# A change to a kernel

A Trainium2 kernel in Tile for eight cores. Each change is traced through the code before it is run; then its result is given, and at the end why.

## The inputs

From the reference program:

~~~python
D_MODEL = 1024
BATCH = 1
SEQ = 2048
DEPTH = 1
GRID_W = 64
MEM_TOKENS = 256
MLSTM_HEADS = 4
MLSTM_QK_DIM = 64
MLSTM_V_DIM = 128
MLSTM_CHUNK = 64
MLSTM_CONV = 5
NA_HEADS = 8
NA_HEAD_DIM = 32
NA_WIN_ROWS = 8
NA_WIN_COLS = 16
MEM_HEADS = 4
MEM_HEAD_DIM = 64
N_BRANCH = 3
D_FF = 4 * D_MODEL
EPS = 1e-6
MLSTM_QK_W = MLSTM_HEADS * MLSTM_QK_DIM
MLSTM_V_W = MLSTM_HEADS * MLSTM_V_DIM
NA_W = NA_HEADS * NA_HEAD_DIM
MEM_W = MEM_HEADS * MEM_HEAD_DIM
IN_SPLITS = (2 * MLSTM_QK_W, MLSTM_V_W, MLSTM_V_W, 2 * MLSTM_HEADS, 2 * MLSTM_HEADS,
             3 * NA_W, MEM_W, N_BRANCH * D_MODEL)
D_IN = sum(IN_SPLITS)
kernel_name = 'hybrid_mlstm_natten_memxattn_block'
_drawn_inputs = setup_float32
def setup_float32(seed: int = 0) -> dict:
    key = jax.random.key(0)
    ks = jax.random.split(key, 24)
    nrm = lambda k, shape, scale: jax.random.normal(k, shape, jnp.float32) * scale
    gain = lambda k, shape: 1.0 + 0.1 * jax.random.normal(k, shape, jnp.float32)
    L = DEPTH
    f_bias = (jnp.linspace(3.0, 6.0, MLSTM_HEADS, dtype=jnp.float32)[None, None, :]
              + nrm(ks[8], (L, 2, MLSTM_HEADS), 0.1))
    return {
        'x': nrm(ks[0], (BATCH, SEQ, D_MODEL), 1.0),
        'mem': nrm(ks[1], (BATCH, MEM_TOKENS, D_MODEL), 1.0),
        'g_mix': gain(ks[2], (L, D_MODEL)),
        'w_in': nrm(ks[3], (L, D_MODEL, D_IN), D_MODEL ** -0.5),
        'conv_w': nrm(ks[4], (L, MLSTM_CONV, 2 * MLSTM_QK_W), MLSTM_CONV ** -0.5),
        'conv_b': nrm(ks[5], (L, 2 * MLSTM_QK_W), 0.02),
        'b_igate': nrm(ks[6], (L, 2, MLSTM_HEADS), 0.1),
        'b_fgate': f_bias,
        'g_mlstm': gain(ks[7], (L, MLSTM_V_W)),
        'w_proj_mlstm': nrm(ks[9], (L, MLSTM_V_W, D_MODEL), MLSTM_V_W ** -0.5),
        'g_na_q': gain(ks[10], (L, NA_HEAD_DIM)),
        'g_na_k': gain(ks[11], (L, NA_HEAD_DIM)),
        'rpb': nrm(ks[12], (L, NA_HEADS, 2 * NA_WIN_ROWS - 1, 2 * NA_WIN_COLS - 1), 0.1),
        'w_proj_na': nrm(ks[13], (L, NA_W, D_MODEL), NA_W ** -0.5),
        'g_mem': gain(ks[14], (L, D_MODEL)),
        'w_mem_kv': nrm(ks[15], (L, D_MODEL, 2 * MEM_W), D_MODEL ** -0.5),
        'g_mem_q': gain(ks[16], (L, MEM_HEAD_DIM)),
        'g_mem_k': gain(ks[17], (L, MEM_HEAD_DIM)),
        'w_proj_mem': nrm(ks[18], (L, MEM_W, D_MODEL), MEM_W ** -0.5),
        'w_out': nrm(ks[19], (L, D_MODEL, D_MODEL), D_MODEL ** -0.5),
        'g_ffn': gain(ks[20], (L, D_MODEL)),
        'w_up': nrm(ks[21], (L, D_MODEL, D_FF), D_MODEL ** -0.5),
        'w_down': nrm(ks[22], (L, D_FF, D_MODEL), D_FF ** -0.5),
    }
def setup_float32(seed=0):
    import zlib
    import numpy as np
    out = dict(_drawn_inputs(seed))
    spreads = {}
    factors = {'conv_b': 32.004,
     'b_igate': 64.0,
     'g_na_q': 6.629,
     'g_na_k': 6.582,
     'rpb': 28.737,
     'g_mem': 6.754,
     'g_mem_q': 8.0,
     'g_mem_k': 8.0,
     'g_mlstm': 7.255}
    for name, (base, spread) in spreads.items():
        noise = np.random.default_rng([zlib.crc32(name.encode()), seed]).standard_normal(out[name].shape)
        drawn = base * np.exp(spread * noise) if base else spread * noise
        out[name] = __import__('jax').numpy.asarray(drawn.astype(out[name].dtype))
    for name, factor in factors.items():
        out[name] = (out[name] * factor).astype(out[name].dtype)
    return out
def setup_inputs():
    return {k: jnp.asarray(v).astype(jnp.bfloat16) for k, v in setup_float32(0).items()}
~~~

## The kernel

This version passes the check below. Parts that the changes do not touch are left out, as marked.

~~~python
import heapq
import math
import concourse.bass as bass
from concourse import mybir
from concourse import dve_ops
BF = mybir.dt.bfloat16
F32 = mybir.dt.float32
AF = mybir.ActivationFunctionType
ALU = mybir.AluOpType
AX = mybir.AxisListType
CORES = [list(range(8))]
EPS = 1e-6
# ... lines 13 to 20 left out
    }
def kernel(tc, ins, outs):
    nc = tc.nc
    out = outs[0]
    V, S, P, T = nc.vector, nc.scalar, nc.gpsimd, nc.tensor
    w_in = ins["w_in"]
    pid = nc.sync.partition_id()
    hd = pid // 2
    import contextlib
    with contextlib.ExitStack() as es:
        cp = es.enter_context(tc.sbuf_pool(name="cst", bufs=1))
        wp = es.enter_context(tc.sbuf_pool(name="wp", bufs=5))
        ap_ = es.enter_context(tc.sbuf_pool(name="act", bufs=1))
        wk = es.enter_context(tc.sbuf_pool(name="wk", bufs=2))
        sm = es.enter_context(tc.sbuf_pool(name="sm", bufs=2))
        psM = es.enter_context(tc.psum_pool(name="psM", bufs=2))
        psF = es.enter_context(tc.psum_pool(name="psF", bufs=2))
        psS = es.enter_context(tc.psum_pool(name="psS", bufs=1))
        psT = es.enter_context(tc.psum_pool(name="psT", bufs=1))
        psV = es.enter_context(tc.psum_pool(name="psV", bufs=1))
        dr = es.enter_context(tc.tile_pool(name="dr", bufs=1, space=bass.MemoryType.DRAM))
        def f4(shape, dt, name):
            return ap_.tile(shape, dt, name=name, tag="f4", bufs=8)
        def m4(shape, dt, name):
            return ap_.tile(shape, dt, name=name, tag="m4", bufs=2)
        def s2(shape, dt, name):
            return ap_.tile(shape, dt, name=name, tag="s2", bufs=3)
        def t2(shape, dt, name):
            return wk.tile(shape, dt, name=name, tag="t2", bufs=5)
        def t2f(shape, dt, name):
            return wk.tile(shape, dt, name=name, tag="t2f", bufs=2)
        def t8(shape, dt, name):
            return ap_.tile(shape, dt, name=name, tag="t8", bufs=3)
        def mmt():
            return psM.tile([128, 512], F32, name="mm", tag="mm")
        def fmt():
            return psF.tile([128, 512], F32, name="fm", tag="fm")
        def tpm():
            return psM.tile([128, 1024], BF, name="tpm", tag="mm")
        def tpf():
            return psF.tile([128, 1024], BF, name="tpf", tag="fm")
        alt = [0]
        def lps():
            alt[0] ^= 1
            return mmt() if alt[0] else fmt()
        def after(inst, other):
            tc.add_manual_dep(inst.ins, other.ins.name, mybir.DependencyInfo(mybir.DependencyClass.Sync, mybir.DependencyReason.DATA), reason="order of loads")
        def wslot():
            return wp.tile([128, 4096], BF, name="w", tag="w")
        def gload(g, eng):
# ... lines 71 to 84 stand in the diff
        gmix = gload("g_mix", nc.scalar)
        nc.sync.dma_start(out=xo[:, 1, :], in_=ins["x"][0, 128:256, :])
        w16 = cp.tile([128, 8, 16], BF, name="w16")
        nc.sync.dma_start(out=w16[:], in_=w_in[0, :, 1536:1552].rearrange("(k p) c -> p k c", p=128))
        gbias = cp.tile([128, 16], BF, name="gbias")
        nc.sync.dma_start(out=gbias[:, 0:8], in_=ins["b_igate"][0:1].rearrange("o d h -> o (d h)").broadcast_to([128, 8]))
        nc.sync.dma_start(out=gbias[:, 8:16], in_=ins["b_fgate"][0:1].rearrange("o d h -> o (d h)").broadcast_to([128, 8]))
        wV = wload(512)
        wq0_ = t8([128, 8, 512], BF, "wq0")
        nc.sync.dma_start(out=wq0_[:], in_=w_in[0, :, 0:512].rearrange("(k p) c -> p k c", p=128))
        wq0 = wq0_[:].rearrange("p k (g h c) -> p k g h c", g=2, h=4)
        wQK = wslot()[:].rearrange("p (k h g c) -> p k h g c", k=8, h=4, g=2)
        for g in range(2):
            (V if g == 0 else P).tensor_copy(out=wQK[:, :, :, g, :], in_=wq0[:, :, g])
        wA = wload(1552)
        gqk = cp.tile([128, 2, 32], BF, name="gqk")
        nc.sync.dma_start(out=gqk[:, 0, :], in_=ins["g_na_q"][0:1, :].broadcast_to([128, 32]))
        nc.sync.dma_start(out=gqk[:, 1, :], in_=ins["g_na_k"][0:1, :].broadcast_to([128, 32]))
        wB = wload(2064)
        cw = cp.tile([128, 5], BF, name="cw")
        cbr = cp.tile([1, 128], BF, name="cbr")
        for i in range(2):
            nc.sync.dma_start(out=cw[64 * i:64 * i + 64, :], in_=ins["conv_w"][0, :, bass.ds(hd * 64 + 256 * i, 64)].rearrange("j c -> c j"), allow_slow_non_contiguous=True)
            nc.sync.dma_start(out=cbr[:, 64 * i:64 * i + 64], in_=ins["conv_b"][0:1, bass.ds(hd * 64 + 256 * i, 64)])
        zt = m4([64, 2112], BF, "zt")
        P.memset(zt[:], 0.0)
        D = dr.tile([64, 15, 192], BF, name="Dt")
        dv = D[:].rearrange("c r x -> c (r x)")
        nc.sync.dma_start(out=dv[:, 0:1440], in_=zt[:, 0:1440])
        nc.sync.dma_start(out=dv[:, 1440:2880], in_=zt[:, 0:1440])
        dfull = D[:]
        rp = ins["rpb"][0, 0]
        nc.sync.dma_start(
            out=bass.AP(dfull.tensor, dfull.offset + 48, [[2881, 64], [192, 15], [1, 31]]),
            in_=bass.AP(rp.tensor, rp.offset, [[0, 64], [31, 15], [1, 31]]))
        bm = cp.tile([128, 16, 64], BF, name="bm")
        V.memset(bm[:], 0.0)
        nc.sync.dma_start(out=bm[0:64, 0:15, :], in_=D[:, :, 63:127])
        mo = m4([128, 2, 1024], BF, "mo")
        nc.sync.dma_start(out=mo[:], in_=ins["mem"][0].rearrange("(a p) d -> p a d", p=128))
        gmem = gload("g_mem", nc.sync)
        gmq = cp.tile([128, 2, 64], BF, name="gmq")
        nc.sync.dma_start(out=gmq[:, 0, :], in_=ins["g_mem_q"][0:1, :].broadcast_to([128, 64]))
        nc.sync.dma_start(out=gmq[:, 1, :], in_=ins["g_mem_k"][0:1, :].broadcast_to([128, 64]))
        gml = cp.tile([128, 512], BF, name="gml")
        nc.sync.dma_start(out=gml[:], in_=ins["g_mlstm"][0:1, :].broadcast_to([128, 512]))
        idb = cp.tile([128, 128], BF, name="idb")
        idf = cp.tile([128, 128], F32, name="idf")
        triu = cp.tile([128, 128], F32, name="triu")
        tril = cp.tile([128, 128], F32, name="tril")
# ... lines 135 to 164 left out
        rmsnorm_T(xo, gmix, fin, t2, tpm)
# ... lines 166 to 221 left out
        for a in range(2):
            ps = mmt()
# ... lines 224 to 226 left out
            psq.append(ps)
# ... lines 228 to 233 left out
            for j in range(2):
                last_n = V.tensor_tensor(out=srcN[:, :, a, 32 * j:32 * j + 32], in0=sq3[:, 8 * j:8 * j + 8, :], in1=gqkf[:, j, :].unsqueeze(1).broadcast_to([128, 8, 32]), op=ALU.mult)
# ... lines 236 to 251 left out
        ones = cp.tile([1, 512], BF, name="ones")
        V.memset(ones[:], 1.0)
        dg = cp.tile([128, 5, 128], BF, name="dg")
        for j in range(5):
            V.tensor_scalar(out=dg[:, j, :], in0=idb[:], scalar1=cwf[:, j:j + 1], scalar2=None, op0=ALU.mult)
        zg = ap_.tile([128, 4, 16], F32, name="zg")
        zT = f4([128, 2052], BF, "zT")
        P.memset(zT[:, 0:2], 0.0)
        P.memset(zT[:, 2050:2052], 0.0)
        vx4 = mv(rM)
        def vx(c):
            return vx4[:, c // 2, c % 2, :]
        W = t8([128, 2, 2048], BF, "W")
        qT2 = f4([128, 2048], BF, "qT2")
        kT = f4([64, 2048], BF, "kT")
        kN = s2([128, 16, 64], BF, "kN")
        qw = f4([128, 2048], BF, "qw")
        vw = f4([128, 2, 16, 65], BF, "vw")
        st = f4([128, 16, 65], F32, "st")
        qnT = f4([32, 2048], BF, "qnT")
        knT = f4([32, 2048], BF, "knT")
        stb = ap_.tile([128, 2, 16, 65], BF, name="stb")
        P.memset(stb[64:128, 0], 0.0)
        P.memset(stb[0:64, 1], 0.0)
        aN = ap_.tile([128, 2, 16], F32, name="aN")
        bN = ap_.tile([128, 4, 16], F32, name="bN")
        ex = ap_.tile([128, 3, 2, 16], F32, name="ex")
        dec = ap_.tile([128, 16], F32, name="dec")
        Ad = dr.tile([2, 16, 128], F32, name="Ad")
        Wd = dr.tile([2, 16, 128], BF, name="Wd")
        hm = s2([128, 16, 64], BF, "hm")
        hmr = s2([128, 8, 128], BF, "hmr")
        hn_ = ap_.tile([128, 16, 32], BF, name="hna")
        hnr = ap_.tile([128, 8, 64], BF, name="hnr")
        og = ap_.tile([128, 2, 512], BF, name="og")
        tg = [ap_.tile([128, 8, 256], BF, name=f"tg{i}") for i in range(3)]
        hmemT = cp.tile([128, 2, 256], BF, name="hmemT")
        kraw = ap_.tile([128, 2, 256], F32, name="kraw")
        vmem = cp.tile([128, 2, 256], BF, name="vmem")
        pbuf = []
        for i in range(2):
            pe = ap_.tile([128, 640], BF, name=f"pe{i}")
            P.memset(pe[:, 576:640], 0.0)
            pbuf.append(pe)
        kmT = ap_.tile([128, 4, 256], BF, name="kmT", tag="s2x", bufs=3)
        qmT = [ap_.tile([128, 4, 256], BF, name=f"qmT{i}", tag="s2x", bufs=3) for i in range(2)]
        heap = []
        done = set()
        clock = [0.0]
        serial = [0]
# ... lines 302 to 378 stand in the diff
            V.tensor_tensor_scan(out=AT[:, 0, :], data0=aT[:, 0, :], data1=aT[:, 0, :], initial=mcol[:, 0:1], op0=ALU.max, op1=ALU.max)
            V.tensor_tensor_scan(out=AT[:, 1, ::-1], data0=aT[:, 1, ::-1], data1=aT[:, 1, ::-1], initial=mcol[:, 1:2], op0=ALU.max, op1=ALU.max)
            pb_ = sm.tile([128, 2, 17], F32, name="pb_")
# ... lines 382 to 397 stand in the diff
            for d in range(2):
                Pd = pb_[:, d, d:d + 16]
                Md = pb_[:, d, 1 - d:17 - d]
                V.scalar_tensor_tensor(out=ex[:, 0, d, :], in0=bN[:, d, :], scalar=-1.0, in1=AN[:, d, :], op0=ALU.mult, op1=ALU.subtract)
                gm = sm.tile([128, 16], F32, name="gm")
# ... lines 403 to 428 stand in the diff
            for j in range(8):
                g, d = j // 2, j % 2
                E_ = ap_.tile([128, 512], F32, name="E", tag="E", bufs=4)
                nc.sync.dma_start(out=E_[:], in_=Ad[d, 4 * g:4 * g + 4].rearrange("c t -> (c t)").unsqueeze(0).broadcast_to([128, 512]))
                tiles.append((g, d, E_))
                if len(tiles) == 4:
                    yield 4.6 if j == 3 else 2.0
                    for t in tiles:
                        spawn(w_piece(*t))
# ... lines 438 to 459 stand in the diff
            for g in range(2):
                V.tensor_tensor(out=qw[:, g * 1024:(g + 1) * 1024], in0=qw[:, g * 1024:(g + 1) * 1024], in1=qT2[:, g * 1024:(g + 1) * 1024], op=ALU.mult)
            for g in range(4):
                spawn(state_step(g))
                yield 1.5
            yield from need("st0", "st1", "st2", "st3")
            for g in range(4):
                yield from need(f"W{g}0", f"W{g}1")
                spawn(out_step(g))
                yield OSTEP
# ... lines 470 to 487 stand in the diff
                    k = c - 1 if d == 0 else 14 - c
# ... lines 489 to 509 stand in the diff
                T.matmul(sc[:, 512:576], lhsT=qnT[:, i * 128:(i + 1) * 128], rhs=knT[:, r0 * 64 + 512:r0 * 64 + 576], start=True, stop=True)
                bt = bi[:].rearrange("p r c -> p (r c)")
# ... lines 512 to 554 stand in the diff
            yield from need(*[f"na{i}" for i in range(16)])
            a2a(hnr[:], hn_[:].rearrange("p (s a) v -> p s (a v)", a=2))
# ... lines 557 to 626 stand in the diff
                ms = sm.tile([128, 1], F32, name="ms")
# ... lines 628 to 654 stand in the diff
                mx = sm.tile([128, 4], F32, name="mx")
# ... lines 656 to 705 stand in the diff
        nc.sync.dma_start(out=pj[0][:, 2:4, :], in_=ins["w_proj_na"][0].rearrange("(k p) c -> p k c", p=128))
        nc.sync.dma_start(out=pj[1], in_=ins["w_proj_mlstm"][0].rearrange("(k p) c -> p k c", p=128))
        wot = [wslot(), wslot()]
        for i in range(2):
            nc.sync.dma_start(out=wot[i][:].rearrange("p (k c) -> p k c", c=1024), in_=ins["w_out"][0, i * 512:(i + 1) * 512, :].rearrange("(k p) c -> p k c", p=128))
        wo_ = lambda kt: wot[kt // 4][:].rearrange("p (k c) -> p k c", c=1024)[:, kt % 4, :]
        yT = f4([128, 8, 256], BF, "yT")
        def branch(hT_, nk, wt, base, bidx, acc, first, last):
            for dp in range(4):
                ps = lps()
                for i in range(2):
                    dt_ = dp * 2 + i
                    for k in range(nk):
                        T.matmul(ps[:, i * 256:(i + 1) * 256], lhsT=wt[:, base + k, dt_ * 128:(dt_ + 1) * 128], rhs=hT_[:, k, :], start=(k == 0), stop=(k == nk - 1))
                tgv = tg[bidx][:, dp * 2:dp * 2 + 2, :].rearrange("p b t -> p (b t)")
                av = acc[:, dp * 2:dp * 2 + 2, :].rearrange("p b t -> p (b t)")
                if first:
                    V.scalar_tensor_tensor(out=av, in0=tgv, scalar=1.0, in1=ps[:], op0=ALU.add, op1=ALU.mult)
                else:
                    t = t2([128, 512], F32, "brt")
                    V.scalar_tensor_tensor(out=t[:], in0=tgv, scalar=1.0, in1=ps[:], op0=ALU.add, op1=ALU.mult)
                    dst = yT[:, dp * 2:dp * 2 + 2, :].rearrange("p b t -> p (b t)") if last else av
                    P.tensor_tensor(out=dst, in0=av, in1=t[:], op=ALU.add)
        yacc = t8([128, 8, 256], F32, "yacc")
        branch(hmemT, 2, pj[0], 0, 2, yacc, True, False)
        hnaT = cp.tile([128, 2, 256], BF, name="hnaT")
        pt = tpm()
        hn3 = cp.tile([128, 2, 256], BF, name="hn3")
        V.tensor_copy(out=hn3[:].rearrange("p a (r c) -> p a r c", r=8), in_=hnr[:].rearrange("p r (a c) -> p a r c", a=2))
        for a in range(2):
            for b in range(2):
                T.transpose(pt[:, (b * 2 + a) * 128:(b * 2 + a + 1) * 128], hn3[:, a, b * 128:(b + 1) * 128], idb[:])
        V.tensor_copy(out=hnaT[:].rearrange("p b t -> p (b t)"), in_=pt[:, 0:512])
        branch(hnaT, 2, pj[0], 2, 1, yacc, False, False)
        hmT = cp.tile([128, 4, 256], BF, name="hmT")
        hv = hmr[:].rearrange("p (h b) (a v) -> p a h b v", b=2, a=2)
        hq = f4([128, 2, 4, 2, 64], F32, "hq")
        sq2 = f4([128, 2, 4, 2, 64], F32, "sq2")
        hmn = s2([128, 2, 512], BF, "hmn")
        for a in range(2):
            V.tensor_copy(out=hq[:, a], in_=hv[:, a])
        hq1 = hq[:].rearrange("p a h b v -> p (a h) (b v)")
        sq1 = sq2[:].rearrange("p a h b v -> p (a h) (b v)")
        V.tensor_tensor(out=sq1, in0=hq1, in1=hq1, op=ALU.mult)
        s8 = sm.tile([128, 8], F32, name="s8")
        V.tensor_reduce(out=s8[:], in_=sq1, axis=AX.X, op=ALU.add)
        r8 = sm.tile([128, 8], F32, name="r8")
        rsq(r8[:], s8[:], 8, 1.0 / 128)
        V.tensor_tensor(out=hq1, in0=hq1, in1=r8[:].unsqueeze(2).broadcast_to([128, 8, 128]), op=ALU.mult)
        V.tensor_tensor(out=hmn[:].rearrange("p a c -> p (a c)"), in0=hq[:].rearrange("p a h b v -> p (a h b v)"), in1=og[:].rearrange("p a c -> p (a c)"), op=ALU.mult)
# ... lines 756 to 772 left out
        rmsnorm_T(x2, gffn, finu, t2, tpm)
        aTt = [t8([128, 16, 256], BF, f"aT{i}") for i in range(2)]
        for c in range(8):
            wu = wslot()
            wu3 = wu[:].rearrange("p (k c) -> p k c", k=8)
            nc.sync.dma_start(out=wu3, in_=ins["w_up"][0, :, c * 512:(c + 1) * 512].rearrange("(k p) c -> p k c", p=128))
            for q in range(2):
# ... lines 780 to 783 left out
                rl = t2([128, 512], BF, "rl")
# ... lines 785 to 788 left out
        for c in range(16):
# ... lines 790 to 796 left out
            nc.sync.dma_start(out=w, in_=ins["w_down"][0, c * 256:(c + 1) * 256, :].rearrange("(k p) c -> p k c", p=128))
            wd.append(w)
        for hf in range(2):
            for a in range(2):
                nq = 2 if hf == 1 and a == 1 else 1
                for q in range(nq):
                    n = 512 // nq
                    c0 = hf * 512 + q * n
                    ps = lps()
                    for k in range(32):
                        T.matmul(ps[:, :n], lhsT=aTt[k // 16][:, k % 16, a * 128:(a + 1) * 128], rhs=wd[k // 2][:, k % 2, c0:c0 + n], start=(k == 0), stop=(k == 31))
                    yo = t2([128, 512], BF, "yo")
                    V.tensor_tensor(out=yo[:, :n], in0=ps[:, :n], in1=x2[:, a, c0:c0 + n], op=ALU.add)
                    for q2 in range(n // 256):
# ... lines 811 to 815 left out
                        nc.sync.dma_start(out=out[0].rearrange("(r a p) d -> a p r d", a=2, p=128)[a, :, :, c0 + q2 * 256:c0 + (q2 + 1) * 256], in_=gth[:])
~~~

## The check

Each version is built for the chip and then run in the instruction-level simulator with its race detector on. The run must end, and the outputs must be finite and agree with the reference within bounds. A version can fail by a data race, a semaphore race, a deadlock, NaN or inf, wrong values, a read of memory that it has not written, or a refusal by the build. The simulator fills memory that was never written with NaN and refuses most reads of bytes that still belong to an earlier tile. Tile gives a tile its slot at its first write; tiles of one tag take their slots in the order in which the code first writes them, while other ready work may be reordered; a deadlock over slots is found when the kernel is built.

## Change 1, to the kernel above

~~~diff
--- before.py
+++ after.py
@@ -71,14 +71,17 @@
             t = ap_.tile([128, 1024], BF, name="gb", tag="gb", bufs=2)
             eng.dma_start(out=t[:], in_=ins[g][0:1, :].broadcast_to([128, 1024]))
             return t
-        def wload(c0, n=512):
+        def wload(c0, n=512, dep=None):
             w = wslot()
             v = w[:, 0:8 * n].rearrange("p (k c) -> p k c", k=8)
-            nc.sync.dma_start(out=v, in_=w_in[0, :, c0:c0 + n].rearrange("(k p) c -> p k c", p=128))
+            ld = nc.sync.dma_start(out=v, in_=w_in[0, :, c0:c0 + n].rearrange("(k p) c -> p k c", p=128))
+            if dep is not None:
+                after(ld, dep)
             return v
         def wload_kv():
             v = wslot()[:].rearrange("p (k c) -> p k c", k=8)
-            nc.sync.dma_start(out=v, in_=ins["w_mem_kv"][0].rearrange("(k p) c -> p k c", p=128))
+            ld = nc.sync.dma_start(out=v, in_=ins["w_mem_kv"][0].rearrange("(k p) c -> p k c", p=128))
+            after(ld, last_n)
             return v
         xo = ap_.tile([128, 2, 1024], BF, name="xo")
         nc.sync.dma_start(out=xo[:, 0, :], in_=ins["x"][0, 0:128, :])
@@ -302,77 +305,103 @@
         def spawn(gen, delay=0.0):
             serial[0] += 1
             heapq.heappush(heap, (clock[0] + delay, serial[0], gen))
+        used = {}
+        lines = {}
+        cap = {"mm": 2, "fm": 2, "sc": 1, "tpn": 1, "pe": 2, "av": 1, "t2": 5}
+        def bank(tag, n=1):
+            me = object()
+            line = lines.setdefault(tag, [])
+            line.append(me)
+            while line[0] is not me or used.get(tag, 0) + n > cap[tag]:
+                yield 0.1
+            line.pop(0)
+            used[tag] = used.get(tag, 0) + n
+        def rel(tag):
+            used[tag] -= 1
         def need(*names):
             while not set(names) <= done:
                 yield 0.3
         def conv_chunk(c):
             sl = slice(c * 512, (c + 1) * 512)
+            yield from bank("mm")
             ps = mmt()
             T.matmul(ps[:], lhsT=cbr[:], rhs=ones[:], start=True, stop=False)
             for j in range(5):
                 T.matmul(ps[:], lhsT=dg[:, j, :], rhs=zT[:, c * 512 + j:c * 512 + j + 512], start=False, stop=(j == 4))
-            yield 1.7
+            yield [('PE', 1.85)]
+            yield from bank("t2")
             th = t2([128, 512], F32, "th")
             S.activation(out=th[:], in_=ps[:], func=AF.Tanh, scale=0.5)
-            yield 0.7
+            yield [('ACT', 0.5)]
             V.scalar_tensor_tensor(out=qT2[0:64, sl], in0=th[0:64, :], scalar=1.0, in1=ps[0:64, :], op0=ALU.add, op1=ALU.mult)
             V.scalar_tensor_tensor(out=kT[:, sl], in0=th[64:128, :], scalar=1.0, in1=ps[64:128, :], op0=ALU.add, op1=ALU.mult)
-            yield 0.7
+            yield [('DVE', 1.22)]
+            rel("mm")
+            rel("t2")
             P.tensor_copy(out=qT2[64:128, sl], in_=qT2[0:64, sl])
-            yield 0.7
+            yield [('POOL', 0.55)]
             done.add(f"conv{c}")
         def conv_stream():
             V.tensor_copy(out=zT[:, 2:2050].rearrange("p (r t) -> p r t", r=8), in_=rM[:, :, 0:256])
-            yield 0.8
+            yield [('DVE', 0.6)]
             for c in range(4):
                 spawn(conv_chunk(c))
                 yield 1.9
             yield from need("conv0", "conv1", "conv2", "conv3")
+            yield from bank("mm")
             pt = tpm()
             for c in range(16):
                 T.transpose(pt[:, c * 64:(c + 1) * 64], kT[:, c * 128:(c + 1) * 128], idb[0:64, 0:64])
-            yield 1.2
+            yield [('PE', 0.6)]
             S.copy(out=kN[:].rearrange("p c d -> p (c d)"), in_=pt[:])
-            yield 0.8
+            yield [('ACT', 0.9)]
+            rel("mm")
             done.add("kN")
         def lstm_stream():
             ifr = rM[:, :, 256:272].rearrange("p r (a t g) -> p r a t g", a=2, t=2)
             V.tensor_tensor(out=zg[:].rearrange("p g (r a) -> p r a g", a=2), in0=ifr[:, :, :, 0, :], in1=ifr[:, :, :, 1, :], op=ALU.add)
-            yield 0.3
+            yield [('DVE', 0.14)]
             LF = zg[:, 2:4, :]
-            bps = mmt()
+            yield from bank("av")
+            bps = psV.tile([128, 512], F32, name="sv", tag="av")
             T.matmul(bps[:, 0:16], lhsT=triu[:], rhs=zg[:, 2, :], start=True, stop=True)
             T.matmul(bps[:, 16:32], lhsT=tril[:], rhs=zg[:, 3, :], start=True, stop=True)
             T.matmul(bps[:, 32:64], lhsT=onef[:], rhs=LF.rearrange("p d c -> p (d c)"), start=True, stop=True)
-            yield 0.6
+            yield [('PE', 0.3)]
             V.tensor_copy(out=bN[:].rearrange("p d c -> p (d c)"), in_=bps[:, 0:64])
             V.tensor_tensor(out=aN[:], in0=zg[:, 0:2, :], in1=bN[:, 0:2, :], op=ALU.subtract)
-            yield 0.5
-            aps = mmt()
+            yield [('DVE', 0.25)]
+            rel("av")
+            yield from bank("av")
+            aps = psV.tile([128, 512], F32, name="sv", tag="av")
             for d in range(2):
                 T.transpose(aps[0:16, d * 128:(d + 1) * 128], aN[:, d, :], idf[:])
-            yield 0.7
+            yield [('PE', 0.3)]
             aT = ap_.tile([16, 2, 128], F32, name="aT")
             V.tensor_copy(out=aT[:].rearrange("p d t -> p (d t)"), in_=aps[0:16, 0:256])
             am = sm.tile([16, 2], F32, name="am")
             V.tensor_reduce(out=am[:], in_=aT[:], axis=AX.X, op=ALU.max)
-            yield 0.9
-            rps = mmt()
+            yield [('DVE', 0.7)]
+            rel("av")
+            yield from bank("av")
+            rps = psV.tile([128, 512], F32, name="sv", tag="av")
             for d in range(2):
                 T.matmul(rps[0:1, d * 16:(d + 1) * 16], lhsT=am[:, d:d + 1], rhs=idf[0:16, 0:16], start=True, stop=True)
-            yield 0.4
+            yield [('PE', 0.1)]
             rows = sm.tile([1, 2, 16], F32, name="rows")
             V.tensor_copy(out=rows[:].rearrange("p d c -> p (d c)"), in_=rps[0:1, 0:32])
             mP = sm.tile([1, 2, 17], F32, name="mP")
             V.memset(mP[:], NEG)
             V.tensor_tensor_scan(out=mP[:, 0, 1:17], data0=rows[:, 0, :], data1=bN[0:1, 2, :], initial=NEG, op0=ALU.max, op1=ALU.add)
             V.tensor_tensor_scan(out=mP[:, 1, 15::-1], data0=rows[:, 1, ::-1], data1=bN[0:1, 3, ::-1], initial=NEG, op0=ALU.max, op1=ALU.add)
-            yield 0.7
-            bc = mmt()
+            yield [('DVE', 0.35)]
+            rel("av")
+            yield from bank("av")
+            bc = psV.tile([128, 512], F32, name="sv", tag="av")
             T.matmul(bc[:, 0:34], lhsT=onef[0:1, :], rhs=mP[:].rearrange("p d c -> p (d c)"), start=True, stop=True)
             for d in range(2):
                 T.matmul(bc[0:16, 64 + d:65 + d], lhsT=mP[:, d, d:d + 16], rhs=onef[0:1, 0:1], start=True, stop=True)
-            yield 0.5
+            yield [('PE', 0.3)]
             mcol = sm.tile([16, 2], F32, name="mcol")
             V.tensor_copy(out=mcol[:], in_=bc[0:16, 64:66])
             AT = ap_.tile([16, 2, 128], F32, name="AT")
@@ -382,16 +411,18 @@
             V.tensor_copy(out=pb_[:].rearrange("p d c -> p (d c)"), in_=bc[:, 0:34])
             mcb = sm.tile([16, 2], F32, name="mcb")
             V.tensor_scalar(out=mcb[:], in0=mcol[:], scalar1=LOGQ, scalar2=None, op0=ALU.add)
-            yield 1.1
+            yield [('DVE', 1.1)]
+            rel("av")
             nc.scalar.dma_start(out=Ad[:].rearrange("d c t -> c d t"), in_=AT[:])
             wiT = ap_.tile([16, 2, 128], BF, name="wiT")
             for d in range(2):
                 S.activation(out=wiT[:, d, :], in_=AT[:, d, :], func=AF.Exp, bias=mcb[:, d:d + 1], scale=-1.0)
-            anp = mmt()
+            yield from bank("av")
+            anp = psV.tile([128, 512], F32, name="sv", tag="av")
             for d in range(2):
                 T.transpose(anp[:, d * 16:(d + 1) * 16], AT[:, d, :], idf[0:16, 0:16])
             spawn(w_stream(), 0.2)
-            yield 0.7
+            yield [('ACT', 0.7), ('PE', 0.2)]
             nc.scalar.dma_start(out=Wd[:].rearrange("d c t -> c d t"), in_=wiT[:])
             AN = ap_.tile([128, 2, 16], F32, name="AN")
             V.tensor_copy(out=AN[:].rearrange("p d c -> p (d c)"), in_=anp[:, 0:32])
@@ -403,26 +434,27 @@
                 V.tensor_tensor(out=gm[:], in0=bN[:, 2 + d, :], in1=Md, op=ALU.subtract)
                 V.tensor_tensor(out=ex[:, 1, d, :], in0=gm[:], in1=Pd, op=ALU.add)
                 V.tensor_tensor(out=ex[:, 2, d, :], in0=gm[:], in1=aN[:, d, :], op=ALU.add)
-            yield 1.2
+            yield [('DVE', 0.95)]
+            rel("av")
             S.activation(out=ex[:], in_=ex[:], func=AF.Exp)
             for d in range(2):
                 nc.sync.dma_start(out=qw[64 * d:64 * d + 64, :], in_=Wd[d].rearrange("c t -> (c t)").unsqueeze(0).broadcast_to([64, 2048]))
-            yield 0.4
+            yield [('ACT', 0.2)]
             V.tensor_copy(out=dec[0:64, :], in_=ex[0:64, 1, 0, :])
             V.tensor_copy(out=dec[64:128, :], in_=ex[64:128, 1, 1, ::-1])
             for d in range(2):
                 P.tensor_tensor(out=vw[:, d, :, :].rearrange("p (r a) v -> p r a v", a=2), in0=vx4, in1=ex[:, 2, d, :].rearrange("p (r a) -> p r a", a=2).unsqueeze(3).broadcast_to([128, 8, 2, 65]), op=ALU.mult)
-            yield 4.0
+            yield [('DVE', 0.16), ('POOL', 3.8)]
             done.add("gates")
         def w_piece(g, d, E_):
             ev = E_[:].rearrange("p (c t) -> p c t", t=128)
             (V if d == 0 else P).tensor_tensor(out=ev, in0=aN[:, d, 4 * g:4 * g + 4].unsqueeze(2).broadcast_to([128, 4, 128]), in1=ev, op=ALU.subtract)
-            yield 0.8
+            yield [('DVE', 0.6) if d == 0 else ('POOL', 1.15)]
             sgn = 1 if d == 0 else -1
             P.affine_select(out=ev, in_=ev, compare_op=ALU.is_ge, fill=NEG, base=0, pattern=[[0, 4], [sgn, 128]], channel_multiplier=-sgn)
-            yield 0.8
+            yield [('POOL', 0.58)]
             S.activation(out=W[:, d, g * 512:(g + 1) * 512], in_=E_[:], func=AF.Exp)
-            yield 0.6
+            yield [('ACT', 0.52)]
             done.add(f"W{g}{d}")
         def w_stream():
             tiles = []
@@ -438,22 +470,24 @@
                         yield 1.3
                     tiles = []
         def state_step(g):
+            yield from bank("mm")
             up = mmt()
             for i in range(4):
                 k = 4 * g + i
                 T.matmul(up[0:64, i * 65:(i + 1) * 65], lhsT=kN[:, k, :], rhs=vw[:, 0, k, :], start=True, stop=True)
                 T.matmul(up[64:128, i * 65:(i + 1) * 65], lhsT=kN[:, 15 - k, :], rhs=vw[:, 1, 15 - k, :], start=True, stop=True)
-            yield 0.8
+            yield [('PE', 0.35)]
             for i in range(4):
                 k = 4 * g + i
                 if k == 0:
                     V.tensor_copy(out=st[:, 0, :], in_=up[:, 0:65])
                 else:
                     V.scalar_tensor_tensor(out=st[:, k, :], in0=st[:, k - 1, :], scalar=dec[:, k:k + 1], in1=up[:, i * 65:(i + 1) * 65], op0=ALU.mult, op1=ALU.add)
-            yield 1.4
+            yield [('DVE', 0.9)]
+            rel("mm")
             for d in range(2):
                 P.tensor_copy(out=stb[64 * d:64 * d + 64, d, 4 * g:4 * g + 4, :], in_=st[64 * d:64 * d + 64, 4 * g:4 * g + 4, :])
-            yield 0.7
+            yield [('POOL', 0.7)]
             done.add(f"st{g}")
         def state_stream():
             yield from need("kN", "gates")
@@ -470,18 +504,22 @@
             yield from need("out0", "out1", "out2", "out3")
             a2a(hmr[:], hm[:].rearrange("p (s a) v -> p s (a v)", a=2))
         def out_step(g):
+            yield from bank("mm")
             sp = mmt()
             for i in range(4):
                 c = 4 * g + i
                 T.matmul(sp[:, i * 128:(i + 1) * 128], lhsT=kT[:, c * 128:(c + 1) * 128], rhs=qT2[0:64, c * 128:(c + 1) * 128], start=True, stop=True)
-            yield 0.6
+            yield [('PE', 0.27)]
+            yield from bank("t2", 2)
             pp = t2([128, 2, 512], BF, "pp")
             dn = sm.tile([128, 2, 4], F32, name="dn")
             hh = t2([128, 2, 4, 64], F32, "hh")
             for d in range(2):
                 V.scalar_tensor_tensor(out=pp[:, d, :], in0=sp[:], scalar=QS, in1=W[:, d, g * 512:(g + 1) * 512], op0=ALU.mult, op1=ALU.mult)
-            for d in range(2):
-                yield 0.8
+            yield [("DVE", 1.22)]
+            rel("mm")
+            for d in range(2):
+                yield from bank("mm")
                 pd = mmt()
                 for i in range(4):
                     c = 4 * g + i
@@ -489,21 +527,26 @@
                     T.matmul(pd[:, i * 65:(i + 1) * 65], lhsT=pp[:, d, i * 128:(i + 1) * 128], rhs=vx(c), start=True, stop=(k < 0))
                     if k >= 0:
                         T.matmul(pd[:, i * 65:(i + 1) * 65], lhsT=qw[:, c * 128:(c + 1) * 128], rhs=stb[:, d, k, :], start=False, stop=True)
-                yield 0.6
+                yield [('PE', 0.5)]
                 p3 = pd[:, 0:260].rearrange("p (c v) -> p c v", v=65)
                 V.scalar_tensor_tensor(out=dn[:, d, :], in0=p3[:, :, 64], scalar=-1.0, in1=ex[:, 0, d, 4 * g:4 * g + 4], op0=ALU.mult, op1=ALU.max)
                 V.tensor_tensor(out=dn[:, d, :], in0=dn[:, d, :], in1=p3[:, :, 64], op=ALU.max)
                 V.reciprocal(out=dn[:, d, :], in_=dn[:, d, :])
                 V.tensor_tensor(out=hh[:, d], in0=p3[:, :, 0:64], in1=dn[:, d, :].unsqueeze(2).broadcast_to([128, 4, 64]), op=ALU.mult)
-            yield 1.0
+                yield [("DVE", 0.65)]
+                rel("mm")
+            rel("t2")
             P.tensor_tensor(out=hm[:, 4 * g:4 * g + 4, :], in0=hh[:, 0], in1=hh[:, 1], op=ALU.add)
-            yield 0.8
+            yield [('POOL', 0.7)]
+            rel("t2")
             done.add(f"out{g}")
         def na_tile(i):
             interior = 2 <= i <= 13
             r0 = 2 * i - 4 if interior else (0 if i < 2 else 24)
             nb = 5 if interior else 4
             n = 576 if interior else 512
+            yield from bank("pe")
+            yield from bank("sc")
             sc = psS.tile([128, 1024], F32, name="sc", tag="sc")
             T.matmul(sc[:, 0:512], lhsT=qnT[:, i * 128:(i + 1) * 128], rhs=knT[:, r0 * 64:r0 * 64 + 512], start=True, stop=True)
             if interior:
@@ -512,43 +555,57 @@
             else:
                 o = r0 - 2 * i + 7
                 bt = bm[:, o:o + 8, :].rearrange("p r c -> p (r c)")
-            yield 0.5
+            yield [('PE', 0.33)]
+            yield from bank("t2")
             sb = t2([128, 576], F32, "sb")
             nmx = sm.tile([128, 1], F32, name="nmx")
             V.custom_op(dve_ops.TENSOR_TENSOR_REDUCE_ADD_MIN, out=sb[:, :n], in0=sc[:, :n], in1=bt, s0=3e38, s1=-1.0, accum_out=nmx[:])
-            yield 1.0
+            yield [('DVE', 0.75)]
+            rel("sc")
             pe = pbuf[i % 2]
             S.activation(out=pe[:, :n], in_=sb[:, :n], func=AF.Exp, bias=nmx[:], scale=-1.0)
-            yield 0.8
+            yield [('ACT', 0.6)]
+            rel("t2")
+            yield from bank("tpn")
             pt = psT.tile([128, 1024], BF, name="tpn", tag="tpn")
             for b in range(nb):
                 T.transpose(pt[:, b * 128:(b + 1) * 128], pe[:, b * 128:(b + 1) * 128], idb[:])
-            yield 0.6
+            yield [('PE', 0.34)]
+            rel("pe")
+            yield from bank("t2")
             pts = t2([128, 640], BF, "pts")
             S.copy(out=pts[:, :nb * 128], in_=pt[:, :nb * 128])
-            yield 0.8
+            yield [('ACT', 0.58)]
+            rel("tpn")
             if i % 4 == 0:
-                av_[0] = psV.tile([128, 4, 33], F32, name="av", tag="av")
+                yield from bank("av")
+                av_[0] = psV.tile([128, 512], F32, name="av", tag="av")[:, 0:132].rearrange("p (j c) -> p j c", j=4)
+            else:
+                yield from need(f"na{i - 1}")
             av = av_[0]
             for b in range(nb):
                 T.matmul(av[:, i % 4, :], lhsT=pts[:, b * 128:(b + 1) * 128], rhs=rN[:, (r0 // 2 + b) // 2, (r0 // 2 + b) % 2, 64:97], start=(b == 0), stop=(b == nb - 1))
-            yield 0.4
+            yield [('PE', 0.16)]
+            rel("t2")
             if i % 4 == 3:
                 rc = sm.tile([128, 4], F32, name="rc")
                 V.reciprocal(out=rc[:], in_=av[:, :, 32])
                 V.tensor_tensor(out=hn_[:, i - 3:i + 1, :], in0=av[:, :, 0:32], in1=rc[:].unsqueeze(2).broadcast_to([128, 4, 32]), op=ALU.mult)
-                yield 0.5
+                yield [('DVE', 0.25)]
+                rel("av")
             done.add(f"na{i}")
         av_ = [None]
         def na_stream():
             for g in range(2):
+                yield from bank("tpn")
                 pt = psT.tile([128, 1024], BF, name="tpn", tag="tpn")
                 for i in range(8):
                     T.transpose(pt[0:64, i * 128:(i + 1) * 128], rN[:, (g * 8 + i) // 2, i % 2, 0:64], idb[:])
-                yield 0.8
+                yield [('PE', 0.55)]
                 V.tensor_copy(out=qnT[:, g * 1024:(g + 1) * 1024], in_=pt[0:32, :])
                 V.tensor_copy(out=knT[:, g * 1024:(g + 1) * 1024], in_=pt[32:64, :])
-                yield 1.5
+                yield [('DVE', 1.2)]
+                rel("tpn")
             for i in range(16):
                 spawn(na_tile(i))
                 yield NSTEP
@@ -557,70 +614,77 @@
         wgl = []
         prev = None
         for c in range(7):
-            wgl.append(wload(1024 if c == 0 else 2064 + c * 512))
+            wgl.append(wload(1024 if c == 0 else 2064 + c * 512, dep=last_n if c >= 2 else None))
             if c == 1:
                 wkv = wload_kv()
         def gate_o(a):
+            yield from bank("fm")
             ps = fmt()
             for k in range(8):
                 T.matmul(ps[:], lhsT=hT[:, a, k, :], rhs=wgl[0][:, k, :], start=(k == 0), stop=(k == 7))
-            yield 2.4
+                if k % 2 == 1:
+                    yield [("PE", 0.53)]
+            spawn(gate_o2(a, ps))
+        def gate_o2(a, ps):
             th = t2f([128, 512], BF, "tho")
             S.activation(out=th[:], in_=ps[:], func=AF.Tanh, scale=0.5)
-            yield 0.8
+            yield [("ACT", 0.5)]
+            rel("fm")
             V.tensor_scalar(out=th[:], in0=th[:], scalar1=1.0, scalar2=0.5, op0=ALU.add, op1=ALU.mult)
             V.tensor_tensor(out=og[:, a, :], in0=th[:], in1=gml[:], op=ALU.mult)
+            yield [("DVE", 0.55)]
         def gate_b(c, q):
+            yield from bank("fm")
             ps = fmt()
             for i in range(2):
                 for k in range(8):
                     T.matmul(ps[:, i * 256:(i + 1) * 256].rearrange("p (a t) -> p a t", a=2), lhsT=wgl[c + 1][:, k, (q * 2 + i) * 128:(q * 2 + i + 1) * 128], rhs=hT[:, :, k, :], start=(k == 0), stop=(k == 7))
-            yield 2.4
+                    if k % 4 == 3:
+                        yield [("PE", 0.53)]
+            spawn(gate_b2(c, q, ps))
+        def gate_b2(c, q, ps):
             S.activation(out=tg[c // 2][:, (c % 2) * 4 + q * 2:(c % 2) * 4 + q * 2 + 2, :].rearrange("p b t -> p (b t)"), in_=ps[:], func=AF.Tanh, scale=0.5)
+            yield [("ACT", 0.5)]
+            rel("fm")
         def gate_stream():
             for a in range(2):
-                spawn(gate_o(a))
-                yield FSTEP
-            for q in range(2):
-                spawn(gate_b(0, q))
-                yield FSTEP
-            spawn(mem_stream())
-            yield 3 * FSTEP
-            for c in range(1, 6):
+                yield from gate_o(a)
+            for c in range(6):
                 for q in range(2):
-                    spawn(gate_b(c, q))
-                    yield FSTEP
+                    yield from gate_b(c, q)
         def memnorm(raw, gi, scale, dsts):
             raw = raw[:].rearrange("p a (h n) -> p (a h) n", n=64)
             sq = m4([128, 1024], F32, "sq")
             sqv = sq[:, :512].rearrange("p (g n) -> p g n", n=64)
             S.activation(out=sqv, in_=raw, func=AF.Square)
-            yield 0.8
+            yield [('ACT', 0.52)]
             ss = sm.tile([128, 8], F32, name="ss")
             V.tensor_reduce(out=ss[:], in_=sqv, axis=AX.X, op=ALU.add)
             rr = sm.tile([128, 8], F32, name="rr")
             V.tensor_scalar(out=ss[:], in0=ss[:], scalar1=1.0 / 64, scalar2=EPS, op0=ALU.mult, op1=ALU.add)
-            yield 0.9
+            yield [('DVE', 0.75)]
             P.tensor_tensor(out=rr[:], in0=ss[:], in1=nhalf[:], op=ALU.pow)
-            yield 1.8
+            yield [('POOL', 1.65)]
             V.tensor_tensor(out=sqv, in0=raw, in1=rr[:].unsqueeze(2).broadcast_to([128, 8, 64]), op=ALU.mult)
             V.scalar_tensor_tensor(out=sqv, in0=sqv, scalar=scale, in1=gmq[:, gi, :].unsqueeze(1).broadcast_to([128, 8, 64]), op0=ALU.mult, op1=ALU.mult)
             kn = m4([128, 8, 3, 64], BF, "kn")
             V.tensor_copy(out=kn[:, :, 0, :], in_=sqv)
-            yield 1.6
+            yield [('DVE', 1.6)]
             P.tensor_tensor(out=kn[:, :, 1, :], in0=sqv, in1=kn[:, :, 0, :], op=ALU.subtract)
             if len(dsts) > 1:
                 P.tensor_copy(out=kn[:, :, 2, :], in_=kn[:, :, 0, :])
-            yield 2.0
+            yield [('POOL', 1.2)]
             knf = kn[:].rearrange("p g t n -> p g (t n)")
             for v, dstT in enumerate(dsts):
+                yield from bank("fm")
                 pt = tpf()
                 for a in range(2):
                     for h in range(4):
                         T.transpose(pt[:, (h * 2 + a) * 128:(h * 2 + a + 1) * 128], knf[:, a * 4 + h, v * 64:v * 64 + 128], idb[:])
-                yield 0.9
+                yield [('PE', 0.55)]
                 S.copy(out=dstT[:].rearrange("p h t -> p (h t)"), in_=pt[:])
-                yield 0.6
+                yield [('ACT', 0.9)]
+                rel("fm")
         def mem_stream():
             mT = m4([128, 8, 256], BF, "mT")
             for a in range(2):
@@ -628,27 +692,32 @@
                 rs = sm.tile([128, 1], F32, name="rs")
                 junk = t2f([128, 1024], BF, "junk")
                 S.activation(out=junk[:], in_=mo[:, a, :], func=AF.Square, accum_out=ms[:])
-                yield 1.2
+                yield [('ACT', 1.05)]
                 V.tensor_scalar(out=ms[:], in0=ms[:], scalar1=1.0 / 1024, scalar2=EPS, op0=ALU.mult, op1=ALU.add)
                 P.tensor_tensor(out=rs[:], in0=ms[:], in1=nhalf[:, 0:1], op=ALU.pow)
-                yield 1.0
+                yield [('POOL', 0.6)]
                 hn = t2f([128, 1024], BF, "hn")
                 V.scalar_tensor_tensor(out=hn[:], in0=mo[:, a, :], scalar=rs[:], in1=gmem[:], op0=ALU.mult, op1=ALU.mult)
-                yield 1.4
+                yield [('DVE', 1.2)]
+                yield from bank("fm")
                 pt = tpf()
                 for k in range(8):
                     T.transpose(pt[:, k * 128:(k + 1) * 128], hn[:, k * 128:(k + 1) * 128], idb[:])
-                yield 0.9
+                yield [('PE', 0.55)]
                 S.copy(out=mT[:, :, a * 128:(a + 1) * 128], in_=pt[:].rearrange("p (k t) -> p k t", k=8))
-                yield 0.8
+                yield [('ACT', 0.9)]
+                rel("fm")
             for a in range(2):
+                yield from bank("fm")
                 ps = fmt()
                 for k in range(8):
                     T.matmul(ps[:], lhsT=mT[:, k, a * 128:(a + 1) * 128], rhs=wkv[:, k, :], start=(k == 0), stop=(k == 7))
-                yield 2.4
+                    if k % 2 == 1:
+                        yield [("PE", 0.53)]
                 S.copy(out=kraw[:, a, :], in_=ps[:, 0:256])
                 S.copy(out=vmem[:, a, :], in_=ps[:, 256:512])
-                yield 0.4
+                yield [('ACT', 0.55)]
+                rel("fm")
             yield from memnorm(kraw, 1, 1.0, [kmT])
             yield from memnorm(qraw, 0, 64.0 ** -0.5, qmT)
             for a in range(2):
@@ -656,50 +725,65 @@
                 sme = sm.tile([128, 4], F32, name="sme")
                 pe = t2f([128, 4, 256], BF, "pem")
                 for hp in range(2):
+                    yield from bank("fm")
                     pm = fmt()
                     for h2 in range(2):
                         h = hp * 2 + h2
                         for v in range(2):
                             T.matmul(pm[:, h2 * 256:(h2 + 1) * 256], lhsT=qmT[v][:, h, a * 128:(a + 1) * 128], rhs=kmT[:, h, :], start=(v == 0), stop=(v == 1))
-                    yield 0.9
+                    yield [('PE', 0.55)]
                     V.tensor_reduce(out=mx[:, 2 * hp:2 * hp + 2], in_=pm[:].rearrange("p (h n) -> p h n", h=2), axis=AX.X, op=ALU.max, negate=True)
-                    yield 0.9
+                    yield [('DVE', 0.6)]
                     for h in range(2 * hp, 2 * hp + 2):
                         S.activation(out=pe[:, h, :], in_=pm[:, (h % 2) * 256:(h % 2 + 1) * 256], func=AF.Exp, bias=mx[:, h:h + 1], accum_out=sme[:, h:h + 1])
-                yield 1.0
+                    yield [("ACT", 0.75)]
+                    rel("fm")
                 V.reciprocal(out=sme[:], in_=sme[:])
                 P.tensor_tensor(out=pe[:], in0=pe[:], in1=sme[:].unsqueeze(2).broadcast_to([128, 4, 256]), op=ALU.mult)
-                yield 2.4
+                yield [('POOL', 2.2)]
+                yield from bank("fm")
                 pt = tpf()
                 for h in range(4):
                     for b in range(2):
                         T.transpose(pt[:, (h * 2 + b) * 128:(h * 2 + b + 1) * 128], pe[:, h, b * 128:(b + 1) * 128], idb[:])
-                yield 0.9
+                yield [('PE', 0.55)]
                 pts = t2f([128, 8, 128], BF, "ptm")
                 S.copy(out=pts[:].rearrange("p h t -> p (h t)"), in_=pt[:])
-                yield 0.9
+                yield [('ACT', 0.9)]
+                rel("fm")
+                yield from bank("fm")
                 om = fmt()
                 for h in range(4):
                     b2, o = h // 2, (h % 2) * 64
                     for b in range(2):
                         T.matmul(om[o:o + 64, b2 * 128:(b2 + 1) * 128], lhsT=vmem[:, b, h * 64:(h + 1) * 64], rhs=pts[:, h * 2 + b, :], start=(b == 0), stop=(b == 1))
-                yield 0.8
+                yield [('PE', 0.35)]
                 V.tensor_copy(out=hmemT[:, :, a * 128:(a + 1) * 128], in_=om[:, 0:256].rearrange("p (b t) -> p b t", b=2))
-                yield 0.5
-        NSTEP, FSTEP, OSTEP = 2.6, 3.2, 2.6
+                yield [('DVE', 0.35)]
+                rel("fm")
+        NSTEP, OSTEP = 2.0, 2.4
         ENG = mybir.EngineType
         with tc.manual_schedule(engines={ENG.PE, ENG.Activation, ENG.DVE, ENG.Pool}):
             spawn(lstm_stream(), 0.0)
             spawn(conv_stream(), 0.1)
             spawn(state_stream(), 0.2)
             spawn(gate_stream(), 0.5)
-            spawn(na_stream(), 5.0)
+            spawn(na_stream(), 4.0)
+            spawn(mem_stream(), 6.0)
+            free = {}
             while heap:
                 t, n, g = heapq.heappop(heap)
+                assert t < 2000, (used, sorted(done), [(x[2].gi_code.co_name, x[2].gi_frame.f_lineno, {k: v for k, v in x[2].gi_frame.f_locals.items() if k in "igcadh"}) for x in heap])
                 clock[0] = t
                 dt = next(g, None)
-                if dt is not None:
-                    heapq.heappush(heap, (t + dt, n, g))
+                if dt is None:
+                    continue
+                if isinstance(dt, list):
+                    for eng, cost in dt:
+                        t = max(t, free.get(eng, 0.0)) + cost
+                        free[eng] = t
+                    dt = 0.15
+                heapq.heappush(heap, (t + dt, n, g))
         wpj = [wslot(), wslot()]
         pj = [w[:].rearrange("p (k c) -> p k c", c=1024) for w in wpj]
         nc.sync.dma_start(out=pj[0][:, 0:2, :], in_=ins["w_proj_mem"][0].rearrange("(k p) c -> p k c", p=128))
~~~

### Trace

1. Diff in order.
   - `wload`/`wload_kv`: some weight loads gain a manual edge to `last_n` (tag "w", 5 slots).
   - `bank`/`rel`: Python counters with caps for mm, fm, sc, tpn, pe, av, t2.
   - `conv_chunk`, `conv_stream`: reserve mm and t2.
   - `lstm_stream`: PSUM temporaries move from mm to `psV` tag "av".
   - `w_piece`, `state_step`: costs; state reserves mm.
   - `out_step`: mm, two t2, mm again per direction.
   - `na_tile`, `na_stream`: pe, sc, t2, tpn, av; `av` becomes a view of [128,512] F32; tile i waits for `na{i-1}`.
   - Gates: run one after another, evacuation spawned apart.
   - `mem_stream`: starts at 6.0 instead of inside the gate stream; reserves fm.
   - Driver: per-engine clock and an assert.

2. Load edges. `last_n` is assigned in the earlier loop, last at a=1, j=1, and `wgl` is built later, so the name is bound. Early calls `wload(512)`, `wload(1552)`, `wload(2064)` pass no dep. `last_n` multiplies `sq3` by `gqkf`, neither of which comes from the new loads, so no cycle shows. `after` only adds an ordering.

3. PSUM space. psM 2, psF 2, psS one [128,1024] F32 tile = 2 banks, psT 2048 bytes = 1, psV 1: 8 banks. The old [128,4,33] F32 tile already took a bank. The 132 columns viewed as (4,33) fit in 512.

4. `lstm_stream` on one av slot. `bps` is read by the copy to `bN`, and all later use is of `bN`; then `rel("av")`. `aps` ends with the copy to `aT`, `rps` with `rows`, `bc` with `mcol` and `pb_` before its `rel`, `anp` with `AN`. Could a later read touch an older temporary? `mcol`, `pb_`, `AN` are SBUF copies. Each next tile's first write follows the last reader in emission order, so the slot frees.

5. `av` in attention. Tile 0 takes the bank and sets `av_[0]`; tile 1 waits for `na0`, which is added after tile 0's matmuls are emitted; so does tile 2 and tile 3. The Trainium skill's PSUM page says two open groups in one bank with a clearing first matmul lose partial sums; here each of the four groups ends before the next begins, on one in-order engine. Tile 4 waits in the av line until tile 3's reciprocal and multiply are emitted, so `av_[0]` is not overwritten early. Last group 12..15 is the same.

6. `pbuf[i % 2]`. Could tile i+2 write before tile i's transposes are emitted? Cap "pe" is 2, and tiles pass sc, ACT and the tpn line in first-come order, so tile i releases pe before i+1. Tile 2 then starts only after tile 0's transposes. Columns 576:640 keep their zeros. Scalars `nmx` (2 slots) are covered by the same cap.

7. t2 slots. `th`, `sb`, `pts` are written directly after reservation and released after their last reader is emitted. `hh` is reserved with `pp` but first written after the first `pd`; the reservation only overstates use. `pp` is released after the second direction's matmuls, `hh` after the Pool add. Live tiles never exceed 5.

8. Can the Python reservations lock? `pts` holders wait for av or `na{i-1}`. tpn is held while pts is requested, so tile i-1 has its pts before tile i; the lowest holder always proceeds, and holders drain. `sb` needs only ACT. `out_step` holds mm while asking for two t2, and holds two t2 while asking for mm. Bad state: steps 0 and 1 hold four t2, steps 2 and 3 hold both mm banks. That needs all four in flight at once with neither of the first two through its last `pd`. They are spawned at least 2.4 apart, and a step's own costs sum to about 4.6 plus small gaps, so step 3 starts 7.2 after step 0. Contention would have to stretch step 0 strongly. The order is deterministic; this remains a small risk.

9. State order. `state_step(g)` reads `st[:, k-1]` of step g-1. The mm line and PE, DVE clocks keep g before g+1, and `stb` copies precede `need("st0",...)`. `out_step` then reads `stb`, `W`, `ex` already emitted. `dn` has 2 slots; the t2 cap of 5 keeps at most two steps with a live `dn`.

10. Weight slots against the PE order. Order of "w": wV, wQK, wA, wB, wgl0, then wgl1 in a freed slot, wkv, wgl2, wgl3, wgl4, wgl5, wgl6. The last loads need slots freed by `gate_o` (wgl0), `gate_b(0)` (wgl1) and the wkv matmuls. Does PE reach `gate_b(5, 0)` before the wkv matmuls, which would lock PE? Gates before it: 2 + 10 = 12, each four pieces of 0.53 + 0.15, so at least about 33 after 0.5, more with attention and conv on PE. `mem_stream` starts at 6.0; per half it costs 1.05 + 0.6 + 1.2 + 0.55 + 0.9 plus gaps, about 5; Pool's 3.8 vw work and the pieces (9.2 in all) may delay it by some microseconds, so wkv matmuls come near 20 to 30. The fm line is first-come, so the gates cannot starve it. The margin is moderate but positive.

11. t2f (2 slots, no counter): `tho`, `junk`, `hn`, `pem`, `ptm`. `gate_o` ends near 3.5 and 7; `junk` dies at its own instruction; `hn` appears after about 8.5. Live at most `tho` plus `hn`, two. Later `pem` and `ptm` are two and sequential with `tho` gone.

12. fm slots. Gates take fm and release after the tanh is emitted; the mem stream holds one at a time and releases after its reader. A gate's accumulation is interleaved on PE with others', but those go to other banks. m4 order mT, sq, kn, sq, kn is inside one stream, and mT's matmuls precede `kn`. Lines 628 to 654 are only partly printed; nothing there is needed.

13. Operands. Every engine instruction keeps its operands; PSUM is read by ACT and DVE only, and Pool operands remain in SBUF.

14. Weighing. No wrong read is found; every released bank has its readers emitted before. The riskiest point is the PE order of wgl6 behind wkv, closed by mem's start at 6.0 against the twelve gates of at least 2.7 each. Second is the mm/t2 cross-hold of step 8, which the 2.4 spacing makes unlikely. The forecast is a pass, with deadlock as the residue.

Verdict before the run: it passes the check (chance of passing: 80 in 100).

### Result

The version passed the check.

## Why change 1 passed

A near version deadlocked:

~~~text
concourse.bass_interp.DeadlockException: Deadlock detected!
Tile pts_1019 (needed by I-1020, InstTensorCopy from kernel.py::564) is waiting for a slot of tag 't2' of pool 'wk' (bufs=5); all of that tag's slots are held by pts_837, pts_904, pts_955, pts_989, sb_1008.
Tile sc_1052 (needed by I-1053, InstMatmult from kernel.py::540) is waiting for a slot of tag 'sc' (without tag= or offset=, a tile's tag is its name) of pool 'psS' (bufs=1); all of that tag's slots are held by sc_1022.
[cut]
~~~

From that version to this one (the hunks that bear on the fault; 4 others are left out):

~~~diff
--- before.py
+++ after.py
@@ -307,9 +307,14 @@
             heapq.heappush(heap, (clock[0] + delay, serial[0], gen))
         used = {}
-        cap = {"mm": 2, "fm": 2, "sc": 1, "tpn": 1, "pe": 2, "av": 1}
-        def bank(tag):
-            while used.get(tag, 0) >= cap[tag]:
+        lines = {}
+        cap = {"mm": 2, "fm": 2, "sc": 1, "tpn": 1, "pe": 2, "av": 1, "t2": 5}
+        def bank(tag, n=1):
+            me = object()
+            line = lines.setdefault(tag, [])
+            line.append(me)
+            while line[0] is not me or used.get(tag, 0) + n > cap[tag]:
                 yield 0.1
-            used[tag] = used.get(tag, 0) + 1
+            line.pop(0)
+            used[tag] = used.get(tag, 0) + n
         def rel(tag):
             used[tag] -= 1
@@ -504,4 +511,5 @@
                 T.matmul(sp[:, i * 128:(i + 1) * 128], lhsT=kT[:, c * 128:(c + 1) * 128], rhs=qT2[0:64, c * 128:(c + 1) * 128], start=True, stop=True)
             yield [('PE', 0.27)]
+            yield from bank("t2", 2)
             pp = t2([128, 2, 512], BF, "pp")
             dn = sm.tile([128, 2, 4], F32, name="dn")
@@ -528,6 +536,8 @@
                 yield [("DVE", 0.65)]
                 rel("mm")
+            rel("t2")
             P.tensor_tensor(out=hm[:, 4 * g:4 * g + 4, :], in0=hh[:, 0], in1=hh[:, 1], op=ALU.add)
             yield [('POOL', 0.7)]
+            rel("t2")
             done.add(f"out{g}")
         def na_tile(i):
@@ -546,4 +557,5 @@
                 bt = bm[:, o:o + 8, :].rearrange("p r c -> p (r c)")
             yield [('PE', 0.33)]
+            yield from bank("t2")
             sb = t2([128, 576], F32, "sb")
             nmx = sm.tile([128, 1], F32, name="nmx")
@@ -551,8 +563,8 @@
             yield [('DVE', 0.75)]
             rel("sc")
-            yield from bank("pe")
             pe = pbuf[i % 2]
             S.activation(out=pe[:, :n], in_=sb[:, :n], func=AF.Exp, bias=nmx[:], scale=-1.0)
             yield [('ACT', 0.6)]
+            rel("t2")
             yield from bank("tpn")
             pt = psT.tile([128, 1024], BF, name="tpn", tag="tpn")
@@ -561,4 +573,5 @@
             yield [('PE', 0.34)]
             rel("pe")
+            yield from bank("t2")
             pts = t2([128, 640], BF, "pts")
             S.copy(out=pts[:, :nb * 128], in_=pt[:, :nb * 128])
@@ -574,4 +587,5 @@
                 T.matmul(av[:, i % 4, :], lhsT=pts[:, b * 128:(b + 1) * 128], rhs=rN[:, (r0 // 2 + b) // 2, (r0 // 2 + b) % 2, 64:97], start=(b == 0), stop=(b == nb - 1))
             yield [('PE', 0.16)]
+            rel("t2")
             if i % 4 == 3:
                 rc = sm.tile([128, 4], F32, name="rc")
~~~

The easiest place to break is tag `t2`: five slots, shared inside the scheduled block by `th`, `pp`, `hh`, `sb` and `pts`. The deciding rule comes from the message: a tile waits while "all of that tag's slots are held". A `pts` keeps its slot until its `av` matmuls, and these are emitted only after `bank("av")` or `need(f"na{i - 1}")`.

In the near version nothing counted `t2`. The copy into `pts_1019` was emitted while `pts_837`, `pts_904`, `pts_955`, `pts_989` and `sb_1008` held all five, and `sc_1052` waited on `sc_1022`. The cycle likely closes because the copy blocks ACT while the held tiles' last readers stand behind instructions that wait for that copy or for `sc`. The message is cut there.

In this version `yield from bank("t2")` stands before `sb` and before `pts`, and `bank("t2", 2)` before `pp` and `hh`. `rel("t2")` follows each last reader's emission, and `cap` holds 5. A `t2` tile's first write inside the scheduled block is therefore emitted only when some slot's earlier last reader is already emitted. `lines` serves requests in order, so later ones cannot overtake a `pts` or a two-slot request.

`lstm_stream` releases `av` without needing `t2`, so the oldest `pts` holder always drains.

On a chip. No chip run of this version is shown, and a pass in the simulator leaves that open.

The trace in hindsight. The forecast was right; steps 7 and 8 decided it, though step 14 ranks another risk first.

Step 10, "need slots freed by `gate_o` (wgl0), `gate_b(0)` (wgl1) and the wkv matmuls", is likely false: slots come from a free pool, so `wgl6` can take the slot of `wgl2` that `gate_b(1)` frees. Step 14 repeats it as the "riskiest point".

Step 8, "sum to about 4.6", is slightly high: 0.27 + 1.22 + 2 × 1.15 + 0.7 = 4.49, or 5.54 with seven gaps of 0.15, still below 7.2.

Step 12, "only partly printed", is false: one diff hunk prints lines 628 to 654 whole.

Step 11, "`gate_o` ends near 3.5 and 7", is false: it leaves out the conv, `lstm_stream` and `na_stream` work on the same PE clock, which puts the first end near 9.

The pass settles the cross-hold of `mm` and `t2` and the `t2f` timing for this schedule. Steps 8, 10 and 11 rested on time estimates.

To carry over. When a hand-ordered schedule shares one slot tag among several streams, check either that each tile reserves a slot before its first write and gives it back only once its last reader is emitted, or that the order of emission itself leaves a slot for each first write. Check too that a holder waiting on something else can always drain.
